# A change to a kernel

A Trainium2 kernel in raw Bass. Each change is traced through the code before it is run; then its result is given, and at the end why.

## The inputs

From the reference program:

~~~python
D_MODEL = 1024
BATCH = 1
SEQ = 512
DEPTH = 2
DA_HEADS = 4
DA_QK_DIM = 64
DA_V_DIM = 2 * DA_QK_DIM
DA_ROT_DIM = DA_QK_DIM // 4
ROPE_THETA = 500000.0
Q_BLOCK = 128
RET_HEADS = 4
RET_QK_DIM = 32
RET_V_DIM = 2 * RET_QK_DIM
RET_THETA = 10000.0
RET_CHUNK = 128
POOL_GROUPS = 4
POOL_DIM = 64
POOL_WINDOWS = (2, 4, 8, 16)
DA_WIDTH = DA_HEADS * DA_V_DIM
RET_WIDTH = RET_HEADS * RET_V_DIM
POOL_WIDTH = POOL_GROUPS * POOL_DIM
MIX_WIDTH = DA_WIDTH + RET_WIDTH + POOL_WIDTH
SPLIT_SIZES = (DA_HEADS * 2 * DA_QK_DIM, DA_HEADS * 2 * DA_QK_DIM, DA_WIDTH,
               RET_HEADS * RET_QK_DIM, RET_HEADS * RET_QK_DIM, RET_WIDTH, RET_WIDTH,
               POOL_WIDTH)
IN_WIDTH = 2560
D_FF = 2816
CONV_WIDTH = 3
EPS = 1e-6
N_META = 16
GRID_W = 64
GLA_HEADS = 4
GLA_DK = 64
GLA_DV = 128
GLA_KEY = GLA_HEADS * GLA_DK
GLA_VAL = GLA_HEADS * GLA_DV
GLA_RANK = 16
GLA_TAU = 16.0
CHUNK = 64
ATT_HEADS = 8
ATT_KV_HEADS = 2
HEAD_DIM = 64
ATT_Q = ATT_HEADS * HEAD_DIM
def setup_inputs(seed=0):
    out = dict(first_inputs(seed))
    for name, value in second_inputs(seed + 1).items():
        if name != "x":
            out[name + "_2"] = value
    return out
def setup_inputs(seed=0):
    import zlib
    import numpy as np
    out = dict(_drawn_inputs(seed))
    spreads = {}
    factors = {'meta_tokens_2': 3.312,
     'norm_gains_2': 4.562,
     'gla_b2_2': 5.688,
     'gla_gn_2': 8.0,
     'q_norm_2': 8.0,
     'k_norm_2': 8.0,
     'b_merge_2': 8.0,
     'final_norm_2': 2.731}
    for name, (base, spread) in spreads.items():
        noise = np.random.default_rng([zlib.crc32(name.encode()), seed]).standard_normal(out[name].shape)
        drawn = base * np.exp(spread * noise) if base else spread * noise
        out[name] = __import__('jax').numpy.asarray(drawn.astype(out[name].dtype))
    for name, factor in factors.items():
        out[name] = (out[name] * factor).astype(out[name].dtype)
    return out
~~~

## The kernel

This version passes the check below. Parts that the changes do not touch are left out, as marked.

~~~python
import math
from contextlib import ExitStack, contextmanager
import numpy as np
import concourse.bass as bass
from concourse import mybir
F32 = mybir.dt.float32
F32R = mybir.dt.float32r
ALU = mybir.AluOpType
ACT = mybir.ActivationFunctionType
AX_X = mybir.AxisListType.X
P = 128
D = 1024
KT = D // P
SEQ = 512
META = 16
TALL = SEQ + META
HALF = TALL // 2
# ... lines 18 to 39 left out
K_ID, K_ONES, K_ONE128, K_BLK, K_PDA, K_PR, K_CAUS, K_REC = 0, 128, 256, 384, 512, 640, 768, 1024
# ... lines 41 to 45 left out
TILES2 = [(0, META)] + [(META + P * i, P) for i in range(4)]
HEADS2 = 8
STEPS2 = HEADS2 * 5
AHEAD = 8
# ... lines 50 to 59 left out
    for j, (a, b, _, _) in enumerate(CHUNKS2):
# ... lines 61 to 74 left out
    for a, b, _, _ in CHUNKS2:
# ... lines 76 to 101 left out
def settle(eng):
    eng.sem_inc(SETTLED[0], 1)
@contextmanager
def loop(eng, trips, events):
# ... lines 106 to 111 left out
        for (t, _), s in zip(events, starts):
            t.loops.pop()
    got = [t.n - s for (t, _), s in zip(events, starts)]
    assert got == [per for _, per in events], (got, [per for _, per in events])
    for (t, per), s in zip(events, starts):
        t.n = s + per * trips
def build(nc, weights, params1, params2, consts1, consts2, tables1, tables2, x_in, meta_in, fnorm, out, stop=None):
    with ExitStack() as ctx:
        def sb(name, shape, dt=F32, c=ctx):
            return c.enter_context(nc.sbuf_tensor(name, shape, dt))
        def sem(name):
            return ctx.enter_context(nc.semaphore(name))
# ... lines 124 to 134 left out
        con = sb("consts", [P, max(NC1, NC2)])
# ... lines 136 to 146 left out
        with ExitStack() as c:
            TH = sb("t_hi", [P, 4, 4, HALF], F32R, c)
            TL = sb("t_lo", [P, 4, 4, HALF], F32R, c)
# ... lines 150 to 153 left out
            P1B = sb("p1_part", [P, 2, HALF], F32, c)
            U2B = sb("u2_part", [P, 2, HALF], F32, c)
            U3B = sb("u3_part", [P, HALF], F32, c)
            W3H, W3L = sb("third_hi", [P, SW], F32R, c), sb("third_lo", [P, SW], F32R, c)
            with ExitStack() as cc:
                cc.enter_context(nc.sbuf_tensor("first_f", [P, 4 * TALL], F32))
                XN = sb("x_normed", [P, KT, TALL], F32, cc)
                TS = sb("t_sums", [P, 4, 4, HALF], F32, cc)
            with ExitStack() as cc:
                F2 = [(sb(f"f_hi{i}", [P, TALL], F32R, cc), sb(f"f_lo{i}", [P, TALL], F32R, cc)) for i in range(SLOTS_F)]
# ... lines 164 to 185 left out
            NC1S = sb("lse_columns", [P, 2, 2, 8], F32R, c)
            lam = sb("lambda", [P, 8], F32, c)
        with ExitStack() as c:
# ... lines 189 to 195 stand in the diff
                VA = sb("va_tokens", [P, 5, 512], F32, cc)
                LG = sb("log_gates", [P, 5, 512], F32, cc)
                QD = sb("q_decayed", [P, 4, TALL], F32, cc)
                KI = sb("k_undecayed", [P, 4, TALL], F32, cc)
# ... lines 200 to 217 stand in the diff
                T0 = sb("merged", [P, TALL], F32, cc)
        mh, ml = xh, xl
        E1, E2 = sq[:, 0, :], sq[:, 1, :]
        RI2 = (rY, ss)
        QSQ, QR, QSIN, QC = (GT[:, 9, :], GT[:, 10, :]), (GT[:, 11, :], GT[:, 12, :]), GT[:, 13, :], (GT[:, 14, :], GT[:, 15, :])
        LR = rY
        acc = [ctx.enter_context(nc.psum_tensor(f"acc{i}", [P, 2, 512], F32)) for i in range(2)]
        M = ctx.enter_context(nc.psum_tensor("misc", [P, 4, 512], F32))
        def view(bank_pair, T, n=P):
            return bank_pair[0:n, 0, 0:T] if T == SEQ else bank_pair[0:n, :, 0:HALF]
# ... lines 228 to 241 left out
        def gain1(norm, m, after=0):
            k = 32 * (now_layer[0] + after) + 8 * norm + m
            return g1[:, k:k + 1]
        def halves(T):
            return [(0, 0, SEQ)] if T == SEQ else [(0, 0, HALF), (1, HALF, HALF)]
# ... lines 247 to 291 left out
        go_full, go_evac, g_sq, g_ms = sem("go_full"), sem("go_evac"), sem("g_sq"), sem("g_ms")
        g_ln, g_r, g_th, g_out, gh_ready, gl_ready = (sem("g_ln"), sem("g_r"), sem("g_th"), sem("g_out"), sem("gh_ready"),
                                                      sem("gl_ready"))
# ... lines 295 to 297 left out
        vt2_full, vh2_ready, vl2_ready, ones2_ready = sem("vt2_full"), sem("vh2_ready"), sem("vl2_ready"), sem("ones2_ready")
        q_sq, q_ms, q_ln, q_r, q_n = sem("q_sq"), sem("q_ms"), sem("q_ln"), sem("q_r"), sem("q_n")
        q_rot, q_cos, q_sin, q_rope = sem("q_rot"), sem("q_cos"), sem("q_sin"), sem("q_rope")
# ... lines 301 to 306 stand in the diff
                                                                sem("mh2_ready"), sem("ml2_ready"))
        ring_in = [sem(f"ring_in{i}") for i in range(4)]
        blk_hi, blk_lo, blk_done = sem("blk_hi"), sem("blk_lo"), sem("blk_done")
# ... lines 310 to 314 left out
        def banks2(n):
            return M[:, n % 2, 0:HALF], M[:, 2, 0:HALF], M[:, 3, 0:HALF]
# ... lines 317 to 346 left out
        def z_bank(t, n):
            return M[0:n, t - 1, :] if t else acc[1][0:n, 0, :]
        def s1_bank(n):
            return acc[n % 2][:, 1, :]
        def ret_q(h):
            return PV[:, 1 + h, :] if h < 3 else PQ[:, 3, :]
        def order1():
            return (0, 1, 6, 7, 2, 4, 5, 3)
        def s2_slot(s):
# ... lines 356 to 361 stand in the diff
        now_layer = [0]
        def at(per_layer, k):
            return now_layer[0] * per_layer + k
# ... lines 365 to 369 left out
        block = ctx.enter_context(nc.Block())
        @block.sync
        def _(sp):
            def x_tiles(j):
                sp.dma_start(x[:, 2 * j:2 * j + 2, META:], x_in[:, 2 * j:2 * j + 2, :]).then_inc(x_rest_in if j else x_lead_in, 16)
# ... lines 375 to 383 left out
            sp.dma_start(x[:, :, 0:META], meta_in).then_inc(x_in_sem, 16)
# ... lines 385 to 398 left out
            def ffn2_strips(q, first, w0):
# ... lines 400 to 419 left out
                for j, (a, b, _, _) in enumerate(CHUNKS2):
                    for n in range(a, b + 1):
# ... lines 422 to 426 left out
                        if n == 3 and q % 2 == 0 and q == 0:
                            sp.dma_start(par[:, 0:NP2], params2[0]).then_inc(loads2, 16)
                            sp.dma_start(con[:, 4 * P:NC2], consts2[:, 4 * P:NC2]).then_inc(loads2, 16)
# ... lines 430 to 474 left out
            for m in range(KT):
                sp.wait_ge(out_ready, m + 1)
                sp.dma_start(out[:, m, :], x[:, m, META:]).then_inc(out_sem, 16)
            sp.wait_ge(out_sem, 16 * KT)
        @block.scalar
        def _(act):
# ... lines 481 to 490 left out
            def split_hi():
                p = strip[0] % 2
                strip[0] += 1
                act.wait_ge(staged[p], stg[p].up(16))
                act.wait_ge(strip_done, free.up())
                nc.scalar.copy(whi[p][:, :], stage[p][:, :]).then_inc(hi_ready, 1)
            def wait_evacuated(k=1):
                act.wait_ge(evacuated, ev.up(k))
            def inverse_rms(dst, src, sem_, tally):
                chain(nc.scalar.activation(dst, src, ACT.Ln, bias=eps_c[0:dst.shape[0], :]))
                nc.scalar.activation(dst, dst, ACT.Exp, scale=-0.5).then_inc(sem_, 1)
# ... lines 502 to 511 left out
            def norm_in(norm, updated):
                for m in range(KT):
# ... lines 514 to 517 left out
                    nc.scalar.activation(xh[:, m, 0:SEQ], xs(m, SEQ), ACT.Copy, scale=gain1(norm, m)).then_inc(xh_ready, 1)
# ... lines 519 to 523 left out
            def y_square(c):
# ... lines 525 to 527 left out
                nc.scalar.activation(sq[:, c % 2, 0:SEQ], acc[c % 2][:, 0, :], ACT.Square).then_inc(sq_ready, 1)
# ... lines 529 to 533 left out
            def fold(c, g=None):
                n = folds[0]
                if g is not None:
                    nc.scalar.activation(xh[:, c, :], x[:, c, :], ACT.Copy, scale=g).then_inc(xh_ready, 1)
# ... lines 538 to 545 left out
            def hi_of(dst, src, scale=1.0):
                nc.scalar.activation(dst, src, ACT.Copy, scale=scale).then_inc(mh_ready, 1)
            def mixer1():
# ... lines 549 to 553 left out
                def vr_out(j):
                    act.wait_ge(vr_full, at(2, j + 1))
                    nc.scalar.copy(VR[:, 2 * j:2 * j + 2, :].rearrange("p a b -> p (a b)"), s1_bank(j)).then_inc(vr_done, 1)
# ... lines 557 to 559 left out
                def ret_inverse(m):
# ... lines 561 to 565 left out
                    nc.scalar.activation(r, r, ACT.Exp, scale=-0.5).then_inc(rr_ready, 1)
                def q_hi(h):
# ... lines 568 to 570 left out
                    nc.scalar.activation(QS1[64:P, b, 1, :], raw[64:P, :], ACT.Copy, scale=0.125).then_inc(q1h_ready, 1)
# ... lines 572 to 579 left out
                def v_hi(h):
                    act.wait_ge(vt1_full, at(4, h + 1))
                    nc.scalar.copy(VH1[:, h % 2, :, :].rearrange("p t v -> p (t v)"), M[:, 3, :]).then_inc(v1h_ready, 1)
# ... lines 583 to 602 left out
                def out_inverse(h):
# ... lines 604 to 606 left out
                    nc.scalar.activation(sq[:, h % 2, 0:SEQ], sq[:, h % 2, 0:SEQ], ACT.Exp, scale=-0.5).then_inc(o1_r, 1)
# ... lines 608 to 614 left out
                nc.scalar.activation(lam[:, 2:4], M[:, 2, 0:2], ACT.Exp, scale=float(D)).then_inc(lam_exp, 1)
# ... lines 616 to 708 left out
                for m in range(2):
                    nc.scalar.activation(RC[:, m, :], PR[:, 4 + m, :], ACT.Tanh, scale=0.5).then_inc(silu_ready, 1)
# ... lines 711 to 766 left out
            def third_hi():
# ... lines 768 to 771 left out
                nc.scalar.copy(W3H[:, :], stage[p][:, :]).then_inc(hi_ready, 1)
            def ffn2(q, gains=None):
                first, base, nxt = free.now() - 3, NB2 * q, [0]
                p0 = first % 2
                def hi_block():
# ... lines 777 to 786 left out
                    nc.scalar.copy(half_of(whi, i, p0)[:, 0:block_width(i)], src).then_inc(blk_hi, 1)
                def x_hi(i):
                    act.wait_ge(xn_made, KT * q + i + 1)
                    nc.scalar.copy(xh[:, ORDER8[i], :], XN[:, ORDER8[i], :]).then_inc(xh_ready, 1)
                def t_hi(a):
                    act.wait_ge(pool_sum, t_count(q, a + 1))
                    nc.scalar.copy(TH[:, a, :, :], TS[:, a, :, :]).then_inc(xh_ready, 1)
                def f_hi(n):
                    nc.scalar.copy(F2[n % SLOTS_F][0][:, :], US[:, :]).then_inc(fh_ready, 1)
                def plain_gate(n):
                    act.wait_ge(strip_done, first + 2 * n + 3)
                    nc.scalar.activation(like(GS[:, :], TALL), view(M[:, 2:4, :] if n else acc[0], TALL), ACT.Silu).then_inc(evacuated, 1)
                def p1(n):
# ... lines 800 to 802 left out
                    nc.scalar.copy(P1B[:, n % 2, :], banks2(n)[0]).then_inc(pair_gate, 1)
                def u2(n):
# ... lines 805 to 807 left out
                    nc.scalar.copy(U2B[:, n % 2, :], banks2(n)[0]).then_inc(pair_gate, 1)
                def u3(n):
# ... lines 810 to 812 left out
                    nc.scalar.copy(U3B[:, :], banks2(n)[0]).then_inc(pair_gate, 1)
                def g1(n):
                    act.wait_ge(pair_sum, sum_at(q, "c11", n))
                    nc.scalar.activation(GS[:, 0:HALF], GS[:, 0:HALF], ACT.Silu).then_inc(pair_gate, 1)
                def g2(n):
                    act.wait_ge(pair_sum, sum_at(q, "c12", n))
                    nc.scalar.activation(GS[:, HALF:TALL], GS[:, HALF:TALL], ACT.Silu).then_inc(pair_gate, 1)
# ... lines 820 to 839 left out
                for j, (a, b, _, _) in enumerate(CHUNKS2):
# ... lines 841 to 859 left out
                    if j < 2:
                        wait_blocks = 3 + 2 * (KT - 2)
                        for _ in range(wait_blocks):
                            hi_block()
                        ev.up(KT)
                    else:
                        logs_and_exps()
                        for _ in range(3):
# ... lines 868 to 877 left out
                                act.wait_ge(blk_done, base + NB2 - 2)
                                split_hi()
                        wait_evacuated()
# ... lines 881 to 886 stand in the diff
                    act.wait_ge(z_full, at(5, t + 1))
                    chain(nc.scalar.activation(LG[0:n, t, :], z_bank(t, n), ACT.Abs))
                    chain(nc.scalar.activation(LG[0:n, t, :], LG[0:n, t, :], ACT.Exp, scale=-1.0))
                def gate_log(t):
                    n = TILES2[t][1]
                    nc.scalar.activation(LG[0:n, t, :], LG[0:n, t, :], ACT.Ln, bias=one_c[0:n, :]).then_inc(lnz_ready, 1)
                def decays(dm):
# ... lines 894 to 896 left out
                    for dst, s in ((E1, 1.0), (E2, -1.0)):
                        nc.scalar.activation(dst[:, 0:272], M[:, 2 * (dm % 2), 0:272], ACT.Exp, scale=s)
                        ins = nc.scalar.activation(dst[:, 272:TALL], M[:, 2 * (dm % 2) + 1, 0:256], ACT.Exp, scale=s)
                    ins.then_inc(e_ready, 1)
                def keys_out(t):
                    n = TILES2[t][1]
                    act.wait_ge(kt_full, at(5, t + 1))
                    nc.scalar.copy(LG[0:n, t, :], tr_bank(t, n, 0)).then_inc(kt_done, 1)
                def values_out(t):
                    n = TILES2[t][1]
                    act.wait_ge(va_full, at(5, t + 1))
                    nc.scalar.copy(VA[0:n, t, :], tr_bank(t, n, 1)).then_inc(va_done, 1)
                def square(i):
                    if i >= 2:
                        act.wait_ge(q_ms, at(5, i - 1))
                    nc.scalar.activation(QSQ[i % 2], QKV[:, PAIRS2[i], :], ACT.Square).then_inc(q_sq, 1)
                def inverse(i):
# ... lines 914 to 916 left out
                    nc.scalar.activation(like(QR[i % 2], T), view(acc[1], T), ACT.Ln, bias=eps_c).then_inc(q_ln, 1)
                    act.wait_ge(q_ln, at(5, i + 1))
                    nc.scalar.activation(QR[i % 2], QR[i % 2], ACT.Exp, scale=-0.5).then_inc(q_r, 1)
                def g_square(h):
                    act.wait_ge(go_evac, at(4, h + 1))
                    act.wait_ge(go_full, at(4, h // 2 * 2 + 2))
                    nc.scalar.activation(QD[:, 2 * (h % 2) + h // 2, :], QKO[:, h, :], ACT.Square).then_inc(g_sq, 1)
                def g_inverse(h):
                    r = QD[:, 2 * (h % 2) + h // 2, :]
                    act.wait_ge(g_ms, at(4, h + 1))
                    nc.scalar.activation(like(r, T), view(acc[1], T), ACT.Ln, bias=eps_c).then_inc(g_ln, 1)
                    act.wait_ge(g_ln, at(4, h + 1))
                    nc.scalar.activation(r, r, ACT.Exp, scale=-0.5).then_inc(g_r, 1)
                def g_tanh(h):
                    nc.scalar.activation(KI[:, 2 * (h % 2) + h // 2, :], RA[:, h, :], ACT.Tanh, scale=0.5).then_inc(g_th, 1)
                def k_hi(kv):
                    r = slice(64 * kv, 64 * kv + 64)
                    nc.scalar.copy(KK[0:64, kv, :], QKV[r, 4, :])
                    nc.scalar.copy(KK[64:P, kv, :], QKV[r, 4, :]).then_inc(kk_ready, 1)
                def q_hi(j):
                    act.wait_ge(q_rope, at(5, j + 2))
                    nc.scalar.copy(QS[0:64, 2 * j, :], QKV[0:64, j, :])
                    nc.scalar.copy(QS[64:P, 2 * j + 1, :], QKV[64:P, j, :]).then_inc(qh_ready, 1)
# ... lines 940 to 1009 left out
                split_hi()
                q_hi(2)
                split_hi()
# ... lines 1013 to 1025 stand in the diff
                    nc.scalar.activation(mh[:, h, :], QKO[:, h, :], ACT.Copy, scale=0.5).then_inc(gh_ready, 1)
                def probs(n):
                    t = n % 5
                    nk = TILES2[t][1]
                    act.wait_ge(t2_full, at(STEPS2, n + 1))
                    if n >= 3:
                        act.wait_ge(plo_ready, at(STEPS2, n - 2))
                    nc.scalar.activation(like(PF[0:nk, n % 3, :], T), view(acc[1], T, nk), ACT.Exp,
                                         scale=0.125).then_inc(p2_ready, 1)
                def inverse_sums(h):
                    act.wait_ge(pv2_done, at(STEPS2, 5 * (h + 1)))
                    if h >= 2:
                        act.wait_ge(on2_ready, at(HEADS2, h - 1))
                    o = M[64:P, 2 * (h % 2):2 * (h % 2) + 2, 0:HALF]
                    r = RI2[h % 2][0:64, :]
                    nc.scalar.activation(like(r, T), o, ACT.Ln).then_inc(ln2_ready, 1)
                    act.wait_ge(ln2_ready, at(HEADS2, h + 1))
                    nc.scalar.activation(r, r, ACT.Exp, scale=-1.0).then_inc(ri2_ready, 1)
                def out_hi(j):
                    act.wait_ge(on2_ready, at(HEADS2, 2 * j + 2))
                    nc.scalar.copy(mh[:, 4 + j, :], sq[:, j % 2, :]).then_inc(mh2_ready, 1)
# ... lines 1047 to 1050 left out
                for n in range(STEPS2 + 5):
                    if n < STEPS2:
                        probs(n)
# ... lines 1054 to 1059 stand in the diff
                        inverse_sums((n - 7) // 5)
                    if n >= 13 and (n - 13) % 10 == 0:
                        out_hi((n - 13) // 10)
            def merge():
                ffr.up(KT)
                act.wait_ge(half_bias, hb.up())
                for c in range(KT):
                    for g in range(2):
                        nc.scalar.activation(GT[:, 2 * c + g, :], GT[:, 2 * c + g, :], ACT.Tanh, scale=0.5,
# ... lines 1069 to 1074 left out
                    nc.scalar.activation(yh[:, c, :], T0[:, :], ACT.Copy, scale=0.5).then_inc(fh_ready, 1)
# ... lines 1076 to 1105 left out
        def _(dve):
# ... lines 1107 to 1124 left out
            def wait_accumulated(strips=1):
                dve.wait_ge(strip_done, data.up(strips))
                slot[0] += 1
                return acc[(slot[0] - 1) % 2]
# ... lines 1129 to 1499 left out
            def ffn2(q, g, gains=None):
# ... lines 1501 to 1541 left out
                def c11(n):
# ... lines 1543 to 1546 left out
                    nc.vector.tensor_tensor(GS[:, 0:HALF], banks2(n)[2], P1B[:, n % 2, :], ALU.add).then_inc(pair_sum, 1)
                def c22(n):
# ... lines 1549 to 1551 left out
                    nc.vector.tensor_tensor(US[:, HALF:TALL], banks2(n)[1], U3B[:, :], ALU.add).then_inc(pair_sum, 1)
                def gate_first(n):
                    dve.wait_ge(blk_done, base + PLACE2["A22", n] + 1)
                    dve.wait_ge(pair_gate, gate_at(q, "g1", n))
                    nc.vector.tensor_tensor(US[:, 0:HALF], banks2(n)[0], GS[:, 0:HALF], ALU.mult).then_inc(pair_sum, 1)
                def c12(n):
# ... lines 1558 to 1561 left out
                    nc.vector.tensor_tensor(GS[:, HALF:TALL], banks2(n)[1], U2B[:, n % 2, :], ALU.add).then_inc(pair_sum, 1)
                def gate_second(n):
                    dve.wait_ge(pair_gate, gate_at(q, "g2", n))
                    nc.vector.tensor_tensor(US[:, HALF:TALL], US[:, HALF:TALL], GS[:, HALF:TALL], ALU.mult).then_inc(pair_sum, 1)
                def update(d):
                    dve.wait_ge(blk_done, base + PLACE2["Db", d] + 1)
                    slot[0] += 1
                    s, xm = acc[(slot[0] - 1) % 2], like(x[:, d % KT, :], TALL)
# ... lines 1570 to 1593 left out
                for j, (a, b, _, _) in enumerate(CHUNKS2):
# ... lines 1595 to 1629 left out
            def strip_out(dst, n=P, bank=0):
                dve.wait_ge(strip_done, data.up())
                link(nc.vector.tensor_tensor(like(dst, TALL), view(acc[bank], TALL, n), like(rB[0:n, :], TALL), ALU.mult),
                     evacuated, ev)
            def maxima(s):
                t, b = s % 5, s // 5 % 2
                nq = TILES2[t][1]
                dve.wait_ge(s2_full, at(STEPS2, s + 1))
                nc.vector.tensor_reduce(MX2[0:nq, b, t:t + 1], view(s2_slot(s), TALL, nq), mybir.AxisListType.XY,
# ... lines 1639 to 1650 stand in the diff
                    n = TILES2[t][1]
                    dve.wait_ge(lnz_ready, at(5, t + 1))
                    nc.vector.scalar_tensor_tensor(LG[0:n, t, :], z_bank(t, n), 0.0, LG[0:n, t, :],
                                                   ALU.min, ALU.subtract).then_inc(lg_ready, 1)
                def decayed(dm):
# ... lines 1656 to 1659 left out
                    first, rest = (META - 1, META + 63) if dm < 2 else (0, META)
# ... lines 1661 to 1664 left out
                def chunk_decays(mt, d):
                    dm = 2 * d + mt
                    dve.wait_ge(kv_full, at(4, dm_order(mt, d) + 1))
                    if mt:
                        dve.wait_ge(go_full, at(4, 2))
                    for g in range(2):
                        dec = DC[:, dm, d + 4 * g:d + 4 * g + 4].unsqueeze(2).to_broadcast([P, 4, P])
# ... lines 1672 to 1685 left out
                def masked(h, g):
# ... lines 1687 to 1691 left out
                    if g == 0:
                        two = lambda a: a[0:META, 0:256].rearrange("p (d k) -> p d k", d=2)[:, :, 0:META]
# ... lines 1694 to 1699 left out
                def gla_out(h):
                    dve.wait_ge(go_full, at(4, h + 1))
# ... lines 1702 to 1712 left out
                def scale(i):
                    j = PAIRS2[i]
                    dve.wait_ge(q_r, at(5, i + 1))
                    nc.vector.scalar_tensor_tensor(QKV[:, j, :], QKV[:, j, :], gain(G_QN if j < 4 else G_KN),
                                                   QR[i % 2], ALU.mult, ALU.mult).then_inc(q_n, 1)
                def rope(i):
# ... lines 1719 to 1721 left out
                    nc.vector.tensor_tensor(like(QSIN, T), view(acc[1], T), like(sin, T), ALU.mult).then_inc(q_sin, 1)
                    dve.wait_ge(q_cos, at(5, i + 1))
                    dve.wait_ge(q_sin, at(5, i + 1))
                    nc.vector.tensor_tensor(QKV[:, PAIRS2[i], :], QC[i % 2], QSIN, ALU.add).then_inc(q_rope, 1)
                def k_lo(kv):
# ... lines 1727 to 1731 left out
                    ins.then_inc(kl_ready, 1)
                def q_lo(j):
# ... lines 1734 to 1736 left out
                    nc.vector.tensor_tensor(QS[0:64, 2 * j + 1, :], QKV[64:P, j, :], QS[64:P, 2 * j + 1, :].bitcast(F32),
                                            ALU.subtract).then_inc(qs_ready, 1)
# ... lines 1739 to 1789 left out
                scale(2)
# ... lines 1791 to 1799 left out
                scale(3)
# ... lines 1801 to 1808 left out
                scale(4)
# ... lines 1810 to 1838 left out
                dve.wait_ge(go_full, at(4, 4))
# ... lines 1840 to 1852 left out
                strip_out(GT[:, 11, :])
                maxima(3)
                split_lo()
# ... lines 1856 to 1862 stand in the diff
                q_lo(3)
                strip_out(GT[:, 13, :])
                maxima(5)
# ... lines 1866 to 1874 left out
                nc.vector.tensor_tensor(VL[0:META, 0, :, 0:64], M[0:META, 1, 0:P].rearrange("p (k v) -> p k v", k=2),
                                        VH[0:META, 0, :, 0:64].bitcast(F32), ALU.subtract).then_inc(vl2_ready, 1)
# ... lines 1877 to 1879 left out
            def attention2(T=TALL):
                def g_lo(h):
                    dve.wait_ge(g_out, at(4, h + 1))
                    dve.wait_ge(gh_ready, at(4, h + 1))
                    nc.vector.scalar_tensor_tensor(ml[:, h, :], QKO[:, h, :], 0.5, mh[:, h, :].bitcast(F32),
                                                   ALU.mult, ALU.subtract).then_inc(gl_ready, 1)
                def probs_lo(n):
                    nk = TILES2[n % 5][1]
                    dve.wait_ge(phi_ready, at(STEPS2, n + 1))
                    if n < 3:
                        dve.wait_ge(gl_ready, at(4, n + 2))
                    if n >= 3:
                        dve.wait_ge(pv2_done, at(STEPS2, n - 2))
                    nc.vector.tensor_tensor(PL[0:nk, n % 3, :], PF[0:nk, n % 3, :], PH[0:nk, n % 3, :].bitcast(F32),
                                            ALU.subtract).then_inc(plo_ready, 1)
                def out(h):
                    dve.wait_ge(ri2_ready, at(HEADS2, h + 1))
                    if h >= 4:
                        dve.wait_ge(ml2_ready, at(4, h // 2 - 1))
                    r = slice(64 * (h % 2), 64 * (h % 2) + 64)
                    o = M[0:64, 2 * (h % 2):2 * (h % 2) + 2, 0:HALF]
                    nc.vector.tensor_tensor(like(sq[r, h // 2 % 2, :], T), o, like(RI2[h % 2][0:64, :], T),
                                            ALU.mult).then_inc(on2_ready, 1)
                g_lo(0)
                for n in range(STEPS2 + 4):
                    if n + AHEAD < STEPS2:
                        maxima(n + AHEAD)
                    if n + AHEAD - 1 < STEPS2:
                        max_block(n + AHEAD - 1)
                    if n < 1:
                        g_lo(1)
                    elif 2 <= n < 4:
                        g_lo(n)
                    if n == STEPS2 - AHEAD + 2:
                        split_lo()
                    if n == STEPS2 - AHEAD + 4:
                        link(nc.vector.tensor_scalar(par[:, G_BM:G_BM + 16], par[:, G_BM:G_BM + 16], 0.5, None, ALU.mult),
                             half_bias, hb)
                    if 0 <= n - 1 < STEPS2:
# ... lines 1919 to 1965 left out
        def _(pool):
# ... lines 1967 to 1971 left out
            def load(dst, src):
                settle(pool)
                pool.dma_start(dst, src).then_inc(param_in, 16)
            def windows(m):
# ... lines 1976 to 1978 left out
                for k, (back, lo, up, frm, to) in enumerate(plan[m]):
# ... lines 1980 to 1984 left out
                    settle(pool)
# ... lines 1986 to 1990 left out
            def mixer1():
# ... lines 1992 to 2007 left out
                settle(pool)
# ... lines 2009 to 2012 left out
                settle(pool)
# ... lines 2014 to 2034 left out
            def layer1():
                if now_layer[0] == 0:
                    load(par[:, 0:NP1], params1[0])
                    load(con[:, 0:NC1], consts1)
# ... lines 2039 to 2042 left out
                with loop(pool, FT, [(prod, 1), (fhr, 1), (ffr, 1)]) as m:
                    pool.wait_ge(prod_ready, prod.up())
                    settle(pool)
# ... lines 2046 to 2053 left out
            def mixer2():
                cos = tb2[:, 0:TALL]
                for i, j in enumerate(PAIRS2):
                    pool.wait_ge(q_n, at(5, i + 1))
# ... lines 2058 to 2071 stand in the diff
                    pool.wait_ge(p2_ready, at(STEPS2, n + 1))
                    if n == 2:
                        pool.wait_ge(gl_ready, at(4, 1))
                    if n >= 3:
                        pool.wait_ge(pv2_done, at(STEPS2, n - 2))
                    nc.gpsimd.tensor_copy(PH[0:nk, n % 3, :], PF[0:nk, n % 3, :]).then_inc(phi_ready, 1)
                def out_lo(j):
                    pool.wait_ge(mh2_ready, at(4, j + 1))
                    nc.gpsimd.tensor_tensor(ml[:, 4 + j, :], sq[:, j % 2, :], mh[:, 4 + j, :].bitcast(F32),
                                            ALU.subtract).then_inc(ml2_ready, 1)
                for n in range(STEPS2 + 5):
                    if n < STEPS2:
# ... lines 2084 to 2086 left out
            def ffn2(q):
                p0 = (LAYERS * LAYER1 + q // 2 * ORD2 + (q % 2) * (ORD2 - 4)) % 2
                def t_sums():
                    b11, b12 = XN[:, 0:4, 0:HALF], XN[:, 0:4, HALF:TALL]
                    b21, b22 = XN[:, 4:KT, 0:HALF], XN[:, 4:KT, HALF:TALL]
# ... lines 2092 to 2140 left out
        def _(pe):
# ... lines 2142 to 2144 left out
            ident, ones = con[:, K_ID:K_ID + P], con[:, K_ONES:K_ONES + P]
            ones128, blk = con[:, K_ONE128:K_ONE128 + P], con[:, K_BLK:K_BLK + P]
# ... lines 2147 to 2239 left out
            def mixer1():
                def rotated(j):
# ... lines 2242 to 2254 left out
                    mm(M[:, 3, :], con[:, perm:perm + P], src, start=True, stop=True).then_inc(rot_full, 1)
# ... lines 2256 to 2631 left out
            def scores(s):
                h, t = s // 5, s % 5
                c0, nq = TILES2[t]
                if t == 0 and h % 2 == 0:
                    pe.wait_ge(qs_ready, at(4, h // 2 + 1))
                if s:
                    pe.wait_ge(s2_max, at(STEPS2, s))
# ... lines 2639 to 2643 left out
            def mixer2():
# ... lines 2645 to 2649 left out
                def gate_logits():
                    pe.wait_ge(evacuated, ev.now() + 1)
                    for t, (c0, n) in enumerate(TILES2):
                        mm(z_bank(t, n), LR[0:64, c0:c0 + n], par[0:64, G_W2:G_W2 + 512], start=True, stop=True).then_inc(z_full, 1)
# ... lines 2654 to 2664 left out
                def keys_turned(t):
                    c0, n = TILES2[t]
# ... lines 2667 to 2670 left out
                def values_turned(t):
                    c0, n = TILES2[t]
# ... lines 2673 to 2698 left out
                def intra(h, g):
# ... lines 2700 to 2705 left out
                    for t in range(2 * g, min(2 * g + 2, 5)):
                        c0, n = TILES2[t]
# ... lines 2708 to 2712 left out
                def intra_out(h, g):
# ... lines 2714 to 2717 left out
                    for t in range(2 * g, min(2 * g + 2, 5)):
                        c0, n = TILES2[t]
# ... lines 2720 to 2725 left out
                def inter_out(h):
                    mt, r = h // 2, slice(64 * (h % 2), 64 * (h % 2) + 64)
                    pe.wait_ge(state_ready, at(4, 2 * mt + 2))
                    for d in range(2):
                        for s in range(8):
                            c0, n = chunks[s + 1 - d]
# ... lines 2732 to 2734 left out
                    ins.then_inc(go_full, 1)
                def head_square(h):
# ... lines 2737 to 2741 left out
                    rows(acc[1], ones128, QD[:, 2 * (h % 2) + h // 2, :]).then_inc(g_ms, 1)
                def mean_square(i):
# ... lines 2744 to 2749 left out
                    rows(acc[1], blk, QSQ[i % 2]).then_inc(q_ms, 1)
                def rotated(i):
                    pe.wait_ge(q_n, at(5, i + 1))
                    rows(acc[1], con[:, K2_PQ:K2_PQ + P], QKV[:, PAIRS2[i], :]).then_inc(q_rot, 1)
# ... lines 2754 to 2835 left out
                pe.wait_ge(kl_ready, at(2, 2))
# ... lines 2837 to 2843 left out
                for t, (c0, n) in enumerate(TILES2):
                    dst = M[0:n, 0, (t - 1) * P:t * P] if t else M[0:n, 1, 0:P]
                    ins = nc.tensor.transpose(dst, QKV[:, 5, c0:c0 + n], ident)
                ins.then_inc(vt2_full, 1)
# ... lines 2848 to 2851 left out
            def merge_tiles(k, bank, tiles):
                p = (strip[0] + k) % 2
                for t in tiles:
                    w, v = whi[p][:, t * P:(t + 1) * P], wlo[p][:, t * P:(t + 1) * P]
                    for x, (ww, part) in enumerate(((w, mh), (w, ml), (v, mh))):
# ... lines 2857 to 2860 left out
            def merge_first_half(k):
                pe.wait_ge(hi_ready, hi.up())
                pe.wait_ge(lo_ready, lo.up())
                if k == 0:
                    pe.wait_ge(gl_ready, at(4, 4))
                    pe.wait_ge(s2_max, at(STEPS2, STEPS2))
                merge_slots.append(next_slot())
                merge_tiles(k, merge_slots[-1], range(4))
            def merge_second_halves():
                pe.wait_ge(ml2_ready, at(4, 3))
                pe.wait_ge(on2_ready, at(HEADS2, HEADS2 - 1))
# ... lines 2872 to 2876 left out
            def attention2():
                assert slot[0] % 2 == 0
                def scores_t(n):
                    h, t = n // 5, n % 5
# ... lines 2881 to 2895 stand in the diff
                    nk = TILES2[t][1]
                    o = M[:, 2 * (h % 2):2 * (h % 2) + 2, :]
                    if t == 0 and h >= 2:
                        pe.wait_ge(on2_ready, at(HEADS2, h - 1))
                    pe.wait_ge(plo_ready, at(STEPS2, n + 1))
                    for x, (v, p) in enumerate(((VH, PH), (VL, PH), (VH, PL))):
                        for a in range(2):
# ... lines 2903 to 2909 stand in the diff
                pe.wait_ge(evacuated, ev.now() + 2)
                scores(AHEAD)
                for n in range(1, STEPS2 + 2):
                    if n + AHEAD < STEPS2:
                        scores(n + AHEAD)
                    if n < STEPS2:
                        scores_t(n)
                    if n == STEPS2:
# ... lines 2918 to 2944 left out
def shape_constants():
# ... lines 2946 to 2971 left out
    for at, a in ((K_ID, ident), (K_ONES, ones), (K_ONE128, ones128), (K_BLK, blk), (K_PDA, pda), (K_PR, prt),
# ... lines 2973 to 2991 left out
    for at, a in ((K_ID, ident), (K_ONES, ones), (K_ONE128, ones128), (K_BLK, blk), (K2_PQ, pq),
                  (K2_CF, fwd / 16), (K2_CB, bwd / 16)):
# ... lines 2994 to 2996 left out
def lay_out(a):
    strips = np.zeros((STRIPS + 2, P, KT, P), np.float32)
    n = 0
    def put(w, c, rows=None, at=0, width=P, cols=None):
        w = w[rows] if rows is not None else w
        k = w.shape[0] // P
        c0 = P * c if cols is None else cols
# ... lines 3004 to 3062 left out
    for at, name in ((C_PRE, "norm_mix_pre"), (C_POST, "norm_mix_post"), (C_SUB, "diff_subln"), (C_RETG, "ret_norm"),
                     (C_PSC, "pool_scale"), (C_MPRE, "norm_mlp_pre"), (C_MPOST, "norm_mlp_post"), (C_CB, "conv_b")):
# ... lines 3065 to 3102 left out
~~~

## The check

Each version is built for the chip and then run in the instruction-level simulator with its race detector on. The run must end, and the outputs must be finite and agree with the reference within bounds. A version can fail by a data race, a semaphore race, a deadlock, NaN or inf, wrong values, a read of memory that it has not written, or a refusal by the build. The simulator fills memory that was never written with NaN and refuses most reads of bytes that still belong to an earlier tile.

## Change 1, to the kernel above

~~~diff
--- before.py
+++ after.py
@@ -189,7 +189,6 @@
             Y1 = sb("y_mix", [P, KT, SEQ], F32, c)
         with ExitStack() as c:
             tb2 = sb("rotary_masks", [P, TB2], F32, c)
-            QKV = sb("qkv2", [P, 6, TALL], F32, c)
             GT = sb("gates", [P, 2 * KT, TALL], F32, c)
             with ExitStack() as cc:
                 VRAW = sb("va_raw", [P, 4, TALL], F32, cc)
@@ -200,18 +199,20 @@
                 DC = sb("chunk_decay", [P, 4, 9], F32, cc)
                 RA = sb("ra", [P, 4, TALL], F32, cc)
                 QKO = sb("qk_then_out", [P, 4, TALL], F32, cc)
+                cc.enter_context(nc.sbuf_tensor("first_keys", [P, 54], F32))
+                QKV = sb("qkv2", [P, 6, TALL], F32, cc)
             with ExitStack() as cc:
                 QS = sb("q_hi_lo", [P, 8, TALL], F32R, cc)
                 KK = sb("k_hi_twice", [P, 2, TALL], F32R, cc)
                 KL = sb("k_lo_twice", [P, 2, TALL], F32R, cc)
-                ON = sb("minus_ones", [P, P], F32R, cc)
                 MX2 = sb("maxima2", [P, 2, 5], F32, cc)
-                NM = sb("max_blocks", [P, 3, TALL], F32R, cc)
+                NM = sb("q_hi_and_maxima", [P, 4, TALL], F32R, cc)
                 VH = sb("v_ones_hi", [P, 5, 2, P], F32R, cc)
                 VL = sb("v_lo", [P, 5, 2, P], F32R, cc)
                 PF = sb("probs2", [P, 3, TALL], F32, cc)
                 PH = sb("probs_hi", [P, 3, TALL], F32R, cc)
                 PL = sb("probs_lo", [P, 3, TALL], F32R, cc)
+                KM = sb("k_lo_and_minus_ones", [P, 4, TALL], F32R, cc)
             with ExitStack() as cc:
                 yh = sb("y_hi", [P, KT, TALL], F32R, cc)
                 yl = sb("y_lo", [P, KT, TALL], F32R, cc)
@@ -301,6 +302,7 @@
         qh_ready, qs_ready = sem("qh_ready"), sem("qs_ready")
         kk_ready, kl_ready = sem("kk_ready"), sem("kl_ready")
         s2_full, s2_max, mxd_ready = sem("s2_full"), sem("s2_max"), sem("mxd_ready")
+        half_ready = sem("half_ready")
         t2_full, p2_ready, phi_ready, plo_ready, pv2_done = (sem("t2_full"), sem("p2_ready"), sem("phi_ready"),
                                                             sem("plo_ready"), sem("pv2_done"))
         ln2_ready, ri2_ready, on2_ready, mh2_ready, ml2_ready = (sem("ln2_ready"), sem("ri2_ready"), sem("on2_ready"),
@@ -356,6 +358,10 @@
             return acc[0] if s >= AHEAD else M[:, 2:4, :]
         def tr_bank(t, n, b):
             return M[0:n, t, :] if t < 4 else acc[1][0:n, b, :]
+        def head_rows(h):
+            return (slice(0, 64), slice(64, P)) if h % 2 == 0 else (slice(64, P), slice(0, 64))
+        def halves_by(h):
+            return 4 + 4 * (h + 1) + max(0, h - 3)
         def dm_order(mt, d):
             return 2 * mt + d
         eps_c, one_c = eps_one[:, 0:1], eps_one[:, 1:2]
@@ -881,6 +887,21 @@
                         fold(KT - 1, gains and gains(KT - 1))
                         act.wait_ge(blk_done, base + NB2)
                         split_hi()
+            def q_beside_maxima(h):
+                r, _ = head_rows(h)
+                act.wait_ge(qs_ready, at(4, h // 2 + 1))
+                nc.scalar.copy(NM[r, h % 4, :], QS[r, h, :].bitcast(F32)).then_inc(half_ready, 1)
+            def max_half(s):
+                h, t = s // 5, s % 5
+                if t == 0:
+                    return
+                _, r = head_rows(h)
+                c0 = TILES2[t][0] + r.start
+                act.wait_ge(s2_max, at(STEPS2, s + 1))
+                if h >= 4:
+                    act.wait_ge(t2_full, at(STEPS2, 5 * (h - 3)))
+                nc.scalar.activation(NM[r, h % 4, c0:c0 + 64], con[r, K_ID + r.start:K_ID + r.stop], ACT.Copy,
+                                     scale=MX2[r, h % 2, t:t + 1]).then_inc(half_ready, 1)
             def mixer2(T=TALL):
                 def gate_exp(t):
                     n = TILES2[t][1]
@@ -1013,13 +1034,19 @@
                 q_hi(3)
                 split_hi()
                 split_hi()
-                act.wait_ge(ones2_ready, at(2, 2))
+                act.wait_ge(ones2_ready, at(9, 1))
                 act.wait_ge(vt2_full, at(1, 1))
                 nc.scalar.copy(VH[:, 1:5, :, 0:64], M[:, 0, :].rearrange("p (t k v) -> p t k v", t=4, k=2))
                 nc.scalar.copy(VH[0:META, 0, :, 0:64],
                                M[0:META, 1, 0:P].rearrange("p (k v) -> p k v", k=2)).then_inc(vh2_ready, 1)
-                split_hi()
-                split_hi()
+                for h in range(4):
+                    q_beside_maxima(h)
+                for s in range(5):
+                    max_half(s)
+                split_hi()
+                max_half(5)
+                split_hi()
+                max_half(6)
                 ev.up(IN2)
             def attention2(T=TALL):
                 def g_hi(h):
@@ -1054,6 +1081,10 @@
                     if n == 0:
                         g_hi(2)
                         g_hi(3)
+                    if n + AHEAD - 1 < STEPS2:
+                        max_half(n + AHEAD - 1)
+                    if n % 5 == 0 and 15 <= n <= 30:
+                        q_beside_maxima(n // 5 + 1)
                     if n == 4:
                         split_hi()
                     if n >= 7 and (n - 7) % 5 == 0 and (n - 7) // 5 < HEADS2:
@@ -1639,12 +1670,15 @@
                                         ALU.max).then_inc(s2_max, 1)
             def max_block(s):
                 h, t = s // 5, s % 5
-                c0, nq = TILES2[t]
+                out, r = head_rows(h)[1], head_rows(h)[0]
+                n, c0 = 64, TILES2[t][0] + r.start
+                if t == 0:
+                    out, r, n, c0 = slice(out.start, out.start + META), slice(0, META), META, 0
                 dve.wait_ge(s2_max, at(STEPS2, s + 1))
-                if h >= 3:
-                    dve.wait_ge(t2_full, at(STEPS2, 5 * (h - 2)))
-                nc.vector.tensor_scalar(NM[0:nq, h % 3, c0:c0 + nq], con[0:nq, K_ID:K_ID + nq], MX2[0:nq, h % 2, t:t + 1], None,
-                                        ALU.mult).then_inc(mxd_ready, 1)
+                if h >= 4:
+                    dve.wait_ge(t2_full, at(STEPS2, 5 * (h - 3)))
+                nc.vector.tensor_tensor(NM[out, h % 4, c0:c0 + n], con[r, K_ID + r.start:K_ID + r.start + n],
+                                        MX2[r, h % 2, t:t + 1].to_broadcast([n, n]), ALU.mult).then_inc(mxd_ready, 1)
             def mixer2(T=TALL):
                 cos, sin = tb2[:, 0:T], tb2[:, T:2 * T]
                 def log_gate(t):
@@ -1856,7 +1890,7 @@
                 q_lo(2)
                 strip_out(GT[:, 12, :], bank=1)
                 maxima(4)
-                dve.wait_ge(ones2_ready, at(2, 2))
+                dve.wait_ge(ones2_ready, at(9, 1))
                 for s in range(4):
                     max_block(s)
                 split_lo()
@@ -2058,14 +2092,19 @@
                     if i >= 2:
                         pool.wait_ge(q_rope, at(5, i - 1))
                     nc.gpsimd.tensor_tensor(QC[i % 2], QKV[:, j, :], cos, ALU.mult).then_inc(q_cos, 1)
-                pool.wait_ge(go_full, at(4, 4))
-                settle(pool)
-                nc.gpsimd.memset(ON[:, :].bitcast(F32), -1.0).then_inc(ones2_ready, 1)
                 pool.wait_ge(g_out, at(4, 4))
                 settle(pool)
                 nc.gpsimd.memset(NM[:, :, :].bitcast(F32), 0.0)
                 nc.gpsimd.memset(VL[:, :, :, 64:P].bitcast(F32), 0.0)
                 nc.gpsimd.memset(VH[:, :, :, 64:P].bitcast(F32), 1.0).then_inc(ones2_ready, 1)
+                pool.wait_ge(kl_ready, at(2, 2))
+                for j in range(4):
+                    k_rows, m_rows = head_rows(j)
+                    pool.wait_ge(qs_ready, at(4, j + 1))
+                    pool.wait_ge(ones2_ready, at(9, 2 * j + 1))
+                    nc.gpsimd.tensor_copy(KM[k_rows, j, :], KL[k_rows, j // 2, :].bitcast(F32)).then_inc(ones2_ready, 1)
+                    pool.wait_ge(ones2_ready, at(9, 2 * j + 2))
+                    nc.gpsimd.memset(KM[m_rows, j, :].bitcast(F32), -1.0).then_inc(ones2_ready, 1)
             def attention2():
                 def probs_hi(n):
                     nk = TILES2[n % 5][1]
@@ -2881,15 +2920,16 @@
                     c0, nk = TILES2[t]
                     if n:
                         pe.wait_ge(p2_ready, at(STEPS2, n))
-                    for x, kk in enumerate((KK, KL)):
-                        for a in range(2):
-                            mm(acc[1][0:nk, a, 0:HALF], kk[:, h // 4, c0:c0 + nk], QS[:, h, HALF * a:HALF * a + HALF],
-                               start=x == 0, stop=False)
+                    for a in range(2):
+                        mm(acc[1][0:nk, a, 0:HALF], KK[:, h // 4, c0:c0 + nk], QS[:, h, HALF * a:HALF * a + HALF],
+                           start=True, stop=False)
                     if t == 0:
+                        pe.wait_ge(ones2_ready, at(9, 2 * (h // 4 * 2 + h % 2) + 3))
                         pe.wait_ge(mxd_ready, at(STEPS2, 5 * (h + 1)))
+                        pe.wait_ge(half_ready, at(5 * HEADS2, halves_by(h)))
                     for a in range(2):
-                        ins = mm(acc[1][0:nk, a, 0:HALF], ON[:, 0:nk], NM[:, h % 3, HALF * a:HALF * a + HALF],
-                                 start=False, stop=True)
+                        ins = mm(acc[1][0:nk, a, 0:HALF], KM[:, h // 4 * 2 + h % 2, c0:c0 + nk],
+                                 NM[:, h % 4, HALF * a:HALF * a + HALF], start=False, stop=True)
                     ins.then_inc(t2_full, 1)
                 def values(n):
                     h, t = n // 5, n % 5
@@ -2903,7 +2943,7 @@
                             ins = mm(o[:, a, 0:HALF], v[0:nk, t, h // 4, :], p[0:nk, n % 3, HALF * a:HALF * a + HALF],
                                      start=t == 0 and x == 0, stop=t == 4 and x == 2)
                     ins.then_inc(pv2_done, 1)
-                pe.wait_ge(ones2_ready, at(2, 2))
+                pe.wait_ge(ones2_ready, at(9, 1))
                 pe.wait_ge(vl2_ready, at(1, 1))
                 pe.wait_ge(evacuated, ev.now() + 1)
                 scores_t(0)
~~~

### Trace

1. Diff in order.
- Layout: `QKV` leaves the position before `GT` and goes to the end of the first inner stack, behind a 54-float pad. `ON` goes. `NM` grows from 3 to 4 slots. `KM` (4×528) comes after `PL`.
- New semaphore `half_ready`; helpers `head_rows` and `halves_by`.
- ACT: `q_beside_maxima` and `max_half` write `NM`, both in mixer2 and in the attention loop.
- DVE: `max_block` writes 64-column halves across partitions.
- `ones2_ready` goes from 2 to 9 per layer.
- Pool: the `ON` memset and its `go_full` wait go; the `KM` copies and memsets come.
- PE: the `KL` and `ON` matmuls become one `KM`×`NM` matmul with three waits.

2. Algebra of the scores. For even h, `head_rows` gives k rows 0:64 and m rows 64:128. `KM` holds k_lo and -1, `NM` holds q_hi and the diagonal of maxima. The product is k_lo·q_hi − max. `KK`×`QS` gives k_hi·(q_hi+q_lo). Only k_lo·q_lo is lost, a term of rounding size. The `KM` index `h // 4 * 2 + h % 2` has the parity of h and takes kv from `KL[.., j // 2]`, so it matches.

3. Does every column get its maximum? Even h, t=1 (c0=16): `max_half` writes rows 64:128, columns 80:144, from identity rows and columns 64:128. `max_block` writes rows 64:128, columns 16:80, from rows 0:64. For t=0 it writes rows 64:80, columns 0:16, from rows 0:16. Odd h mirrors this, with t=0 in rows 0:16. The rest is zero from the memset, and h+4 rewrites the same positions. Both SBUF inputs of the `tensor_tensor` start in the same quadrant, so the Trainium skill's hang warning for unequal input quadrants does not bite.

4. Counts. `ones2_ready`: the memset gives 1, copy j gives 2j+2, memset j gives 2j+3, nine in all. PE waits for 2j+3. `half_ready` for h=0: four q copies and `max_half(1..4)` make 8, and `halves_by(0)`=8. For h=4: the q copy falls at n=15 (15//5+1=4), `max_half(21..24)` at n=14..17, making 5+20=25; `halves_by(4)`=4+20+1=25. The total is 8+32=40=5·8. The counts agree.

5. Reuse of `NM` and `MX2`. `max_half(21)` waits for `t2_full` 5, before the q copy at n=15 on the same ACT queue. `maxima(s+10)` needs `scores(s+10)`, issued after `scores_t(s+1)`, which waits for `p2_ready` s+1 from `probs(s)`. ACT ran `max_half(s)` earlier. Both are ordered.

6. Addresses, in floats from the start of the inner stacks. First stack: `VRAW` 0–2112, `VA` –4672, `LG` –7232, `QD` –9344, `KI` –11456, `DC` –11492, `RA` –13604, `QKO` –15716, pad –15770, `QKV` –18938. Second stack: `QS` –4224, `KK` –5280, `KL` –6336, `MX2` –6346, `NM` –8458, `VH` –9738, `VL` –11018, `PF` –12602, `PH` –14186, `PL` –15770, `KM` –17882. `KM[j]` lies exactly over `QKV[:, j, :]`. The growth at the top is 216 bytes per partition. Rounding small tensors to 32 bytes moves both sides by a few floats and keeps the picture.

7. Is `KM[j]` written over a live `QKV[j]`? Pool waits for `qs_ready` j+1, after `q_lo(j)`, the last printed reader. The key and value pairs 4 and 5 lie above 17882. `NM` now reaches `QD[2]` (8288–8816). The memset waits for `g_out` 4, after the squares and tanh values were consumed. These close.

8. What of the tensors behind `NM`? They all moved by 528−128=400 floats against `QKO`, and `PH` and `PL` are written while `QKO` is still being read. `QKO[0]` starts at 13604, `[1]` at 14132, `[2]` at 14660, `[3]` at 15188.
Old `PL` slots: 13786–14314 (heads 0, 1), 14314–14842 (1, 2), 14842–15370 (2, 3). The guard `if n < 3: dve.wait_ge(gl_ready, at(4, n + 2))` asks for 2, 3, 4 heads, exactly these.
New slots: 14186–14714 (heads 1 and 2), 14714–15242 (2 and 3), 15242–15770 (3). The guard is unchanged.

9. `PH` first. Slot 1 is 13130–13658 and touches `QKO[0]`, but the explicit wait stands only at n==2. `probs_hi(1)` needs `p2_ready` 2, hence `scores_t(1)`, behind `scores(9)`, which waits for `s2_max` 9 from `maxima(8)`. That follows `g_lo(0)` on the strict FIFO of VectorE. Slot 2 touches `QKO[1]`; it needs `scores(10)`, hence `maxima(9)`, behind `g_lo(1)`. Both are ordered.

10. `PL` slot 0. DVE loop: n=0 runs `maxima(8)`, `max_block(7)`, `g_lo(1)`. At n=1 there is no `g_lo`; the branch `if 0 <= n - 1 < STEPS2` opens for the first time. Its body is left out, but the guard asking n+2 heads fits `probs_lo(n - 1)` there. `probs_lo(0)` waits for `phi_ready` 1 and `gl_ready` 2, then writes partitions 0:16 of 14186–14714. Floats 14660–14714 are `QKO[0:16, 2, 0:54]`. `g_lo(2)` comes only at n=2 and reads them.

11. And the other reader? On ACT the order is `probs(0)`, then under `if n == 0:` `g_hi(2)`, `g_hi(3)`. `g_hi(2)` reads `QKO[:, 2, :]`. The DVE write depends on `p2_ready` 1 (fired by `probs(0)`, before `g_hi(2)`), `phi_ready` 1 and `gl_ready` 2, which needs `gh_ready` 2 only. `maxima(9)` needs PE's `scores(9)`, which does not pass through `g_hi(2)`. Nothing orders the ACT read of `QKO[2]` against the DVE write of `PL[0:16, 0, :]`.

12. Slot 1: `probs_lo(1)` at n=2 asks for three heads, yet covers 15188–15242, columns 0:54 of `QKO[3]` in all 128 partitions. `g_lo(3)` at n=3 then reads probability residues and puts them into `ml[:, 3, :]`. `g_hi(3)` precedes `probs(1)` on ACT, so its read is ordered.

13. Weighing. The new algebra, the counts and the `KM`/`QKV` overlay hold. The 400-float shift makes the old `gl_ready` thresholds one head short. The first effect met is the unordered pair `g_hi(2)` on ACT against `probs_lo(0)` on DVE, which a race detector should report whatever the timing. The corrupted `ml` rows for heads 2 and 3 would follow if the run got that far. The forecast is a data race; the remaining doubt is the unseen loop body and the allocator's placement.

Verdict before the run: it fails with a data race (chance of passing: 8 in 100).

### Result

The version failed with a data race.

~~~text
RaceCondition: Single-core race (core 0)
WRITE(probs_lo) without proper synchronization with prior op READ(qk_then_out) which is Activation instruction #1195, but this WRITE is only synchronized with Activation instructions through #1194.
Prior Instruction I-3799 : ACT Activation out=[dt.float32r@x_hi_set+1056:[[4224, 128], [1, 528]]] in=[dt.float32@qk_then_out_set+1056:[[2112, 128], [1, 528]], 0, 0.5, 0] func=ActivationFunctionType.Copy  update:S[gh_ready]++1
Current Instruction I-10926 : DVE TensorTensor wait:S[gl_ready]>=2 out=[dt.float32r@probs_lo_set:[[1584, 16], [1, 528]]] in=[dt.float32@probs2_set:[[1584, 16], [1, 528]], dt.float32@probs_hi_set:[[1584, 16], [1, 528]]] op=AluOpType.subtract  update:S[plo_ready]++1
~~~

## Trying a fix

Steps 10 and 11 found this: I-3799, `qk_then_out_set+1056`, is `g_hi(2)`; I-10926 is `probs_lo(0)`, waiting only for `gl_ready` 2. A repair needs thresholds 3, 4, 4, with `g_lo(2)` and `g_lo(3)` one trip earlier to avoid self-deadlock. The `probs_hi` guards are equally short.

~~~diff
--- before.py
+++ after.py
@@ -1922,5 +1922,5 @@
                     dve.wait_ge(phi_ready, at(STEPS2, n + 1))
                     if n < 3:
-                        dve.wait_ge(gl_ready, at(4, n + 2))
+                        dve.wait_ge(gl_ready, at(4, min(n + 3, 4)))
                     if n >= 3:
                         dve.wait_ge(pv2_done, at(STEPS2, n - 2))
@@ -1941,8 +1941,6 @@
                     if n + AHEAD - 1 < STEPS2:
                         max_block(n + AHEAD - 1)
-                    if n < 1:
-                        g_lo(1)
-                    elif 2 <= n < 4:
-                        g_lo(n)
+                    if n < 3:
+                        g_lo(n + 1)
                     if n == STEPS2 - AHEAD + 2:
                         split_lo()
@@ -2110,6 +2108,6 @@
                     nk = TILES2[n % 5][1]
                     pool.wait_ge(p2_ready, at(STEPS2, n + 1))
-                    if n == 2:
-                        pool.wait_ge(gl_ready, at(4, 1))
+                    if 1 <= n < 3:
+                        pool.wait_ge(gl_ready, at(4, n))
                     if n >= 3:
                         pool.wait_ge(pv2_done, at(STEPS2, n - 2))
~~~

`gl_ready` 3 follows both reads of `QKO[2]`, and 4 both of `QKO[3]`, so each `PL` slot is free before its write. `g_lo(2)` needs `g_hi(2)`, which follows only `probs(0)`, so no cycle appears. The left-out loop body likely calls `probs_lo(n - 1)`; an earlier call would deadlock. A second fault could still hide in later attention steps or in the moved `GT` and `QKV`, but the printed counts hold. Chance of passing: 82 in 100.

The patched version failed with a data race.

~~~text
RaceCondition: Single-core race (core 0)
WRITE(stage3) without proper synchronization with prior op READ(y_hi) which is PE instruction #11613, but this WRITE is only synchronized with PE instructions through #11564. The current op is SDMA packets on HWDGE queue of SP (qSPDynamicHW) engines 0,1,2,3,4,5,6,7,8,9,10,11,12,13,14,15 (#457 on engine 0).
Prior Instruction I-28369 :  PE Matmult wait:S[lo_ready]>=247 out=[dt.float32@acc1_set:[[1024, 128], [1, 264]]] in=[dt.float32r@y_hi_set:[[4224, 128], [1, 264]], dt.float32r@w_hi0_set:[[1024, 128], [1, 128]]] start_tensor_calc=True stop_tensor_calc=False tile_size=(128, 128) tile_position=(0, 0) 
[cut]
~~~

### A second try, on top of the first

The `qk_then_out` race is gone; this one lay hidden behind it. The message, which is cut, says that an SP DMA writes `stage3` while PE #11613, I-28369, reads `y_hi`; the write is ordered only after PE #11564. Moving `QKV` from before `GT` took 6×528 = 3168 floats from under every later tensor. `yh` starts 16×528 = 8448 floats past `GT`'s start, formerly 3168 higher: that strip belonged to the tail of `GT`, which the merge finishes with. The left-out prefetch likely waits only for that. A repair has to put `yh`, `yl` and `T0` back at their old addresses. A 3168-float pad before `yh` does so, whereas later DMA waits would touch left-out lines. The stack ends at 3168+17×528 = 12144, below `QKV`'s end at 18938.

~~~diff
--- before.py
+++ after.py
@@ -215,4 +215,5 @@
                 KM = sb("k_lo_and_minus_ones", [P, 4, TALL], F32R, cc)
             with ExitStack() as cc:
+                cc.enter_context(nc.sbuf_tensor("before_y", [P, 6 * TALL], F32))
                 yh = sb("y_hi", [P, KT, TALL], F32R, cc)
                 yl = sb("y_lo", [P, KT, TALL], F32R, cc)
~~~

With the pad, `yh` leaves the bytes of `stage3` and regains its former place, so the old prefetch waits fit again. `T0` now lies over `PF` instead of `VH`; `values(39)`, the last reader of `VH`, also waits for `plo_ready` 40, after every use of `PF`, so the merge is likely ordered. `GT` stays 3168 floats lower, and a left-out early write there, or in the next layer, remains the risk. Chance of passing: 77 in 100.

The patched version passed the check.

The run confirms that the three hunks and the pad together pass, though no hunk was tested alone and nothing was run on a chip. The patch cures both faults. `probs_lo(0)` now comes after `g_hi(2)`, the order that the first message found missing. "The `probs_hi` guards are equally short" misleads: step 9 had ordered those writes, so their new waits are likely spare. What the `stage3` prefetch waits for stays a guess at left-out lines, and where `stage3` lies is not printed either, so that `yh` now leaves all its bytes is inferred. "A repair has to put `yh`, `yl` and `T0` back" is too strong: a DMA that waits for the PE reads of `yh` would be ordered too.

## Why change 1 failed

The rule, from the code and the message: a write over reused bytes must be ordered after every earlier use of them, on every engine. Before the change `PL` slot 0 ended at 14314, inside head 1, and each later slot reached one head further, so `at(4, n + 2)` sufficed.

The second fault has the same rule, one level further out: a tensor moved out of the layout shifts all that follow it, and a wait fitted to the old neighbour need not cover the new one. `y_hi` was likely protected by its address, 3168 floats higher, which the pad restores.

A chip could be harmed by the first fault. By the printed waits nothing orders the pair, and the Trainium skill has engines synchronize only through semaphores. The failing version was not run on a chip.

The trace in hindsight. The forecast was right. Step 11 decided it, naming the exact pair, built on the addresses of steps 6, 8 and 10; recounted, these hold.

Step 13 is false in part: "makes the old gl_ready thresholds one head short". That is true for slots 0 and 1. Slot 2, 15242–15770, needs four heads and `n + 2` gives 4.

Step 10 inferred from left-out lines that `probs_lo(n - 1)` runs at n=1. Step 6 assumed the allocator's placement. The first message confirms the overlap and the wait value 2, not the loop position.

Step 6 measured from the start of the inner stacks, so it could not see that `GT` and these stacks had all moved down. It also left out the third stack. That is where the second fault lay.

Step 12's fault, residues in head 3 read by `g_lo(3)`, was not run by itself. The patched version lacks it, since `probs_lo(1)` waits for all four heads and `g_lo(3)` comes before it.

To carry over. When a change moves, resizes or drops a tensor in a stack that overlays another, recompute absolute addresses in every stack, the later phases' included. Then compare what each shifted tensor covers with its guard and with all the engines and DMAs that use those bytes.
